# Output projection of the mixer: scheduling of the attention half, storage of the normalised convolution halves, and storage of the split FFN operands

A Trainium2 kernel in Tile, reviewed for correctness before it was run.

## The reference

~~~python
import math
import jax, jax.numpy as jnp
from jax import lax
import numpy as np
D_MODEL = 1024
BATCH = 1
SEQ = 1024
DEPTH = 2
N_META = 16
D_MIX = D_MODEL
ATTN_WIDTH = D_MIX // 2
CONV_CH = D_MIX - ATTN_WIDTH
N_ATTN_HEADS = 4
V_HEAD_DIM = ATTN_WIDTH // N_ATTN_HEADS
HEAD_DIM = V_HEAD_DIM // 2
QK_WIDTH = N_ATTN_HEADS * 2 * HEAD_DIM
IN_WIDTH = 2 * QK_WIDTH + ATTN_WIDTH + 2 * CONV_CH
CONV_WIDTH = 31
D_FF = -(-8 * D_MODEL // (3 * 256)) * 256
ROPE_THETA = 10000.0
Q_BLOCK = 128
NORM_EPS = 1e-5
kernel_name = "hybrid_diffattn_conformer_conv_swiglu"
def rmsnorm(x, g):
    x32 = x.astype(jnp.float32)
    y = x32 * lax.rsqrt(jnp.mean(x32 * x32, axis=-1, keepdims=True) + NORM_EPS)
    return (y * g.astype(jnp.float32)).astype(x.dtype)
def layer_norm(x, g, b):
    x32 = x.astype(jnp.float32)
    mu = jnp.mean(x32, axis=-1, keepdims=True)
    xc = x32 - mu
    y = xc * lax.rsqrt(jnp.mean(xc * xc, axis=-1, keepdims=True) + NORM_EPS)
    return (y * g.astype(jnp.float32) + b.astype(jnp.float32)).astype(x.dtype)
def rope_tables(length, dtype):
    pos = jnp.arange(length, dtype=jnp.float32)
    inv = ROPE_THETA ** (-jnp.arange(0, HEAD_DIM, 2, dtype=jnp.float32) / HEAD_DIM)
    ang = pos[:, None] * inv[None, :]
    ang = jnp.concatenate([ang, ang], axis=-1)
    return jnp.cos(ang).astype(dtype), jnp.sin(ang).astype(dtype)
def apply_rope(t, cos, sin):
    c = cos[None, :, None, None, :]
    s = sin[None, :, None, None, :]
    t1, t2 = jnp.split(t, 2, axis=-1)
    return t * c + jnp.concatenate([-t2, t1], axis=-1) * s
def diff_attention(q, k, v, lam, sub_g, lam_init):
    B, L = q.shape[0], q.shape[1]
    n_blk = -(-L // Q_BLOCK)
    L_pad = n_blk * Q_BLOCK
    pad = L_pad - L
    q = jnp.pad(q, ((0, 0), (0, pad), (0, 0), (0, 0), (0, 0)))
    k = jnp.pad(k, ((0, 0), (0, pad), (0, 0), (0, 0), (0, 0)))
    v = jnp.pad(v, ((0, 0), (0, pad), (0, 0), (0, 0)))
    qb = q.reshape(B, n_blk, Q_BLOCK, N_ATTN_HEADS, 2, HEAD_DIM).transpose(1, 0, 2, 3, 4, 5)
    k_pos = jnp.arange(L_pad)
    scale = HEAD_DIM ** -0.5
    def one_block(args):
        q_blk, start = args
        s = jnp.einsum('bqhcd,bkhcd->bhcqk', q_blk, k).astype(jnp.float32) * scale
        q_pos = start + jnp.arange(Q_BLOCK)
        mask = k_pos[None, :] <= q_pos[:, None]
        s = jnp.where(mask, s, -jnp.inf)
        p = jax.nn.softmax(s, axis=-1)
        a = p[:, :, 0] - lam * p[:, :, 1]
        return jnp.einsum('bhqk,bkhe->bqhe', a.astype(v.dtype), v)
    starts = jnp.arange(n_blk) * Q_BLOCK
    o = lax.map(one_block, (qb, starts))
    o = o.transpose(1, 0, 2, 3, 4).reshape(B, L_pad, N_ATTN_HEADS, V_HEAD_DIM)[:, :L]
    o = rmsnorm(o, sub_g) * (1.0 - lam_init)
    return o.reshape(B, L, ATTN_WIDTH)
def conformer_conv(u, conv_w, conv_b, ln_g, ln_b):
    a, gate = jnp.split(u, 2, axis=-1)
    z = a * jax.nn.sigmoid(gate)
    z = lax.conv_general_dilated(
        z, conv_w[:, None, :], window_strides=(1,), padding=((CONV_WIDTH - 1, 0),),
        dimension_numbers=('NWC', 'WIO', 'NWC'), feature_group_count=CONV_CH)
    z = z + conv_b
    z = layer_norm(z, ln_g, ln_b)
    return jax.nn.silu(z)
def setup_inputs(seed: int = 0) -> dict:
    key = jax.random.key(seed)
    ks = jax.random.split(key, 20)
    f = jnp.float32
    nrm = lambda k, shape, s: jax.random.normal(k, shape, f) * s
    return {
        "x": nrm(ks[0], (BATCH, SEQ, D_MODEL), 1.0),
        "meta_tokens": nrm(ks[1], (N_META, D_MODEL), 1.0),
        "norm1_g": 1.0 + nrm(ks[2], (DEPTH, D_MODEL), 0.02),
        "w_in": nrm(ks[3], (DEPTH, D_MODEL, IN_WIDTH), D_MODEL ** -0.5),
        "b_glu": nrm(ks[4], (DEPTH, 2 * CONV_CH), 0.02),
        "conv_w": nrm(ks[5], (DEPTH, CONV_WIDTH, CONV_CH), CONV_WIDTH ** -0.5),
        "conv_b": nrm(ks[6], (DEPTH, CONV_CH), 0.02),
        "conv_ln_g": 1.0 + nrm(ks[7], (DEPTH, CONV_CH), 0.02),
        "conv_ln_b": nrm(ks[8], (DEPTH, CONV_CH), 0.02),
        "lam_q1": nrm(ks[9], (DEPTH, HEAD_DIM), 0.1),
        "lam_k1": nrm(ks[10], (DEPTH, HEAD_DIM), 0.1),
        "lam_q2": nrm(ks[11], (DEPTH, HEAD_DIM), 0.1),
        "lam_k2": nrm(ks[12], (DEPTH, HEAD_DIM), 0.1),
        "subln_g": 1.0 + nrm(ks[13], (DEPTH, V_HEAD_DIM), 0.02),
        "w_out": nrm(ks[14], (DEPTH, D_MIX, D_MODEL), D_MIX ** -0.5),
        "norm2_g": 1.0 + nrm(ks[15], (DEPTH, D_MODEL), 0.02),
        "w_gate_up": nrm(ks[16], (DEPTH, D_MODEL, 2 * D_FF), D_MODEL ** -0.5),
        "w_down": nrm(ks[17], (DEPTH, D_FF, D_MODEL), D_FF ** -0.5),
        "final_g": 1.0 + nrm(ks[18], (D_MODEL,), 0.02),
    }
def reference(x, meta_tokens, norm1_g, w_in, b_glu, conv_w, conv_b, conv_ln_g, conv_ln_b,
              lam_q1, lam_k1, lam_q2, lam_k2, subln_g, w_out, norm2_g, w_gate_up, w_down,
              final_g):
    B, S, D = x.shape
    meta = jnp.broadcast_to(meta_tokens[None].astype(x.dtype), (B, N_META, D))
    h = jnp.concatenate([meta, x], axis=1)
    L = S + N_META
    cos, sin = rope_tables(L, x.dtype)
    for l in range(DEPTH):
        lam_init = 0.8 - 0.6 * math.exp(-0.3 * l)
        hn = rmsnorm(h, norm1_g[l])
        proj = hn @ w_in[l]
        q, k, v, u = jnp.split(proj, [QK_WIDTH, 2 * QK_WIDTH, 2 * QK_WIDTH + ATTN_WIDTH], axis=-1)
        q = apply_rope(q.reshape(B, L, N_ATTN_HEADS, 2, HEAD_DIM), cos, sin)
        k = apply_rope(k.reshape(B, L, N_ATTN_HEADS, 2, HEAD_DIM), cos, sin)
        v = v.reshape(B, L, N_ATTN_HEADS, V_HEAD_DIM)
        lam = (jnp.exp(jnp.sum(lam_q1[l].astype(jnp.float32) * lam_k1[l].astype(jnp.float32)))
               - jnp.exp(jnp.sum(lam_q2[l].astype(jnp.float32) * lam_k2[l].astype(jnp.float32)))
               + lam_init)
        attn_out = diff_attention(q, k, v, lam, subln_g[l], lam_init)
        conv_out = conformer_conv(u + b_glu[l], conv_w[l], conv_b[l],
                                  conv_ln_g[l], conv_ln_b[l])
        h = h + jnp.concatenate([attn_out, conv_out], axis=-1) @ w_out[l]
        hn = rmsnorm(h, norm2_g[l])
        gate, up = jnp.split(hn @ w_gate_up[l], 2, axis=-1)
        h = h + (jax.nn.silu(gate) * up) @ w_down[l]
    h = rmsnorm(h, final_g)
    return h[:, N_META:]
_drawn_inputs = setup_inputs
def setup_inputs(seed=0):
    import zlib
    import numpy as np
    out = dict(_drawn_inputs(seed))
    spreads = {}
    factors = {'b_glu': 4.189,
     'conv_ln_g': 4.256,
     'conv_ln_b': 4.811,
     'lam_q1': 4.018,
     'subln_g': 3.867,
     'norm2_g': 3.143,
     'final_g': 2.916}
    for name, (base, spread) in spreads.items():
        noise = np.random.default_rng([zlib.crc32(name.encode()), seed]).standard_normal(out[name].shape)
        drawn = base * np.exp(spread * noise) if base else spread * noise
        out[name] = __import__('jax').numpy.asarray(drawn.astype(out[name].dtype))
    for name, factor in factors.items():
        out[name] = (out[name] * factor).astype(out[name].dtype)
    return out
~~~

## The kernel before

This version deadlocked:

~~~text
DeadlockException: Deadlock detected!
Tile S965_4936 (needed by I-4938, InstTensorTensor from kernel.py::231) is waiting for a slot of tag 'S' of pool 'sp' (bufs=15); all of that tag's slots are held by S867_4393, S868_4394, S869_4397, S870_4398, S871_4401, S872_4402, S873_4405, S874_4406, S956_4894, S958_4911, S960_4927, S961_4928, S962_4931, S963_4932, S964_4935.
Tile tr986_5065 (needed by I-5066, InstMatmult from kernel.py::221) is waiting for a slot of tag 'tr' of pool 'pp' (bufs=2); all of that tag's slots are held by tr975_4992, tr977_4994.
Tile pj995_5123 (needed by I-5124, InstMatmult from kernel.py::221) is waiting for a slot of tag 'pj' of pool 'pp' (bufs=3); all of that tag's slots are held by pj976_4993, pj978_4995, pj987_5080.
Tile w1019_5286 (needed by I-5288, InstActivation from kernel.py::230) is waiting for a slot of tag 'w' of pool 'wp' (bufs=16); all of that tag's slots are held by w1000_5161, w1006_5216, w1007_5217, w1015_5278, w1016_5280, w1017_5282, w1018_5284, w969_4945, w970_4946, w980_4998, w981_4999, w983_5013, w984_5014, w989_5096, w990_5097, w999_5160.
If the tiles on a line above must be live at the same time, raise bufs= for their tag or give some of them another tag.
  line 1089, in kernel: with tile.TileContext(nc) as tc:
~~~

Parts that the change does not touch are left out, as marked.

~~~python
import math
from contextlib import ExitStack
from itertools import chain
import numpy as np
import concourse.bass as bass
import concourse.tile as tile
from concourse import mybir
F32 = mybir.dt.float32
F32R = mybir.dt.float32r
BF16 = mybir.dt.bfloat16
AF = mybir.ActivationFunctionType
ALU = mybir.AluOpType
AX = mybir.AxisListType
P = 128
META = 16
L = 1040
D = 1024
KD = D // P
DEPTH = 2
NH = 4
HD = 64
CCH = 512
CW = 31
DFF = 2816
NF = DFF // P
EPS = 1e-5
GROUPS = ((3, 3, 3, 3, 3, 3, 4), (3, 3, 3, 3, 3, 3, 4))
NQ = 9
KCH = ((0, 400), (400, 912), (912, 1040))
CH0 = ((0, 272), (272, 656), (656, 1040))
CH1 = ((16, 528), (528, 1040))
HALVES = ((0, 528), (528, 1040))
CHF = ((16, 528), (528, 784), (784, 1040))
CHL = ((0, 352), (352, 696), (696, 1040))
SW = 1056
WB = 16
TW = 520
LA = 2
PRODS = ("a11", "s3", "s2", "s1", "a12", "a22", "s4")
OCN = (0, 4, 1, 5, 2, 6, 3, 7)
RA = 2.0
DVEJ = (0, 1)
BGSTEP = 2300.0
AHEAD = 1
CB = 2
SB = 15
PS_BUFS = {"pj": 3, "sc": 3, "tr": 2}
TB = 5
S8 = 8
NS = L // S8
PC = {}
# ... lines 52 to 60 left out
NPAR = _cols()
def key_chunks(n):
    m = -(-n // 512)
    b = [2 * (j * n // (2 * m)) for j in range(m)] + [n]
    return list(zip(b, b[1:]))
def tok(i):
    return (0, META) if i == 0 else (META + P * (i - 1), META + P * i)
def build(tc, xT, w_in, w_out, w_gu, w_down, params, lams, ctab, consts, tabs, outT):
    nc = tc.nc
    V, S, G, T_ = nc.vector, nc.scalar, nc.gpsimd, nc.tensor
    ctx = ExitStack()
    pool = lambda name, bufs, **kw: ctx.enter_context(tc.tile_pool(name=name, bufs=bufs, **kw))
# ... lines 73 to 83 left out
    def big(dt=F32):
        return sp.tile([P, SW], dt, tag="S", name=nm("S"), bufs=SB)
    def pair(dt=F32):
        return sp.tile([P, 2, L], dt, tag="ST", name=nm("ST"), bufs=2)
    def ptile():
        return sp.tile([P, L + 4], F32, tag="p", name=nm("p"), bufs=4)
# ... lines 90 to 92 left out
    def tmp(dt=F32):
        return tp.tile([P, TW], dt, tag="T", name=nm("T"), bufs=TB)
    def slot(dt=F32):
        return wp.tile([P, 4 * P], dt, tag="w", name=nm("w"), bufs=WB)
    phase = []
    def open_phase(name):
        phase.append(ExitStack())
        phase.append(phase[0].enter_context(tc.tile_pool(name=name, bufs=1, reuse_waits="tile")))
    def close_phase():
        phase.pop()
        phase.pop().close()
    def small(n=NQ):
        return tp.tile([P, 16], F32, tag="small", name=nm("s"), bufs=16)
    def ps(tag):
        return pp.tile([P, 512], F32, tag=tag, name=nm(tag), bufs=PS_BUFS[tag])
    par = cp.tile([P, NPAR], F32, name="par")
    con = cp.tile([P, 2 * P + 16], F32, name="con")
    ones = cp.tile([P, P], F32, name="ones")
    onem = cp.tile([P, P], F32, name="onem")
    hh = [hp.tile([P, L], F32R, name=f"hh{k}") for k in range(KD)]
    hl = [hp.tile([P, L], F32R, name=f"hl{k}") for k in range(KD)]
# ... lines 114 to 144 left out
    def spread(rc, blocks=range(NQ), out=None):
        r = big() if out is None else out
        for k0, k1 in KCH:
            bl = [i for i in blocks if k0 <= tok(i)[0] < k1]
# ... lines 149 to 152 left out
            for i in bl:
                a, b = tok(i)
                n_ = b - a
                V.tensor_scalar(dg[:n_, a - k0:b - k0], ident[:n_, :n_], rc[:n_, i:i + 1], None, op0=ALU.mult)
                T_.matmul(pb[:, a - k0:b - k0], lhsT=ones[:n_, :], rhs=dg[:n_, a - k0:b - k0],
                          start=True, stop=True)
            lo, hi = tok(bl[0])[0], tok(bl[-1])[1]
            S.activation(r[:, lo:hi], pb[:, lo - k0:hi - k0], AF.Copy)
        return r
    mhalf = cp.tile([P, 16], F32, name="mhalf")
    S.activation(mhalf, ones[:, :16], AF.Copy, scale=-0.5)
    def wsplit(src, kn, scale=None, where=None):
        w = []
        for b0 in range(0, kn, 4):
            b1 = min(kn, b0 + 4)
            n = (b1 - b0) * P
            raw = slot()
            rw = raw[:, :n]
            nc.sync.dma_start(rw, src[:, b0:b1, :].rearrange("p k n -> p (k n)"))
            if where is None:
                hi, lo = slot(F32R)[:, :n], slot(F32R)[:, :n]
            else:
                hi, lo = where[:, b0 * P:b1 * P], where[:, (kn + b0) * P:(kn + b1) * P]
            if scale is None:
                S.activation(hi, rw, AF.Copy)
                V.tensor_tensor(lo, rw, hi.bitcast(F32), op=ALU.subtract)
            else:
                S.activation(hi, rw, AF.Copy, scale=scale)
                V.scalar_tensor_tensor(lo, rw, scale, hi.bitcast(F32), op0=ALU.mult, op1=ALU.subtract)
            w += [(hi[:, k * P:(k + 1) * P], lo[:, k * P:(k + 1) * P]) for k in range(b1 - b0)]
        return w
    plan, made = [], {}
    def make_plan(sub_ts):
        for l in range(DEPTH):
            for b in range(20):
                plan.append((("in", l, b), (w_in[l, b], KD), False))
            oa = lambda n: plan.append((("oa", l, n), (w_out[l, n, :, 0:4, :], 4, sub_ts[l]), False))
            for n in range(KD - 1):
                oa(n)
            for n in OCN:
                if n == KD - 1:
                    oa(n)
                plan.append((("oc", l, n), (w_out[l, n, :, 4:8, :], 4), False))
            f0 = 0
            for gi, gn in enumerate(GROUPS[l]):
                for n in range(KD):
                    end = l == DEPTH - 1 and gi == len(GROUPS[l]) - 1
                    plan.append((("dn", l, gi, n), (w_down[l, n, :, f0:f0 + gn, :], gn), end and n >= 4))
                f0 += gn
    made_n = [0]
    def make(i):
        while made_n[0] <= i:
            k, args, own = plan[made_n[0]]
            made[k] = wsplit(*args, where=big(F32R) if own else None)
            made_n[0] += 1
    def fetch(*key):
        i = [p[0] for p in plan].index(key)
        make(i)
        j = i + AHEAD
        if j < len(plan) and not (plan[j][0][0] == "dn" and plan[j][0][3] == 0):
            make(j)
        return made.pop(key)
    def prefetch(*key):
        make([p[0] for p in plan].index(key))
    def mm3(out, w, xs, c0, c1):
        n = len(xs)
        for q, (wi, xi) in enumerate(((0, 0), (0, 1), (1, 0))):
            for k in range(n):
                T_.matmul(out, lhsT=w[k][wi], rhs=xs[k][xi][:, c0:c1],
                          start=(q == 0 and k == 0), stop=(q == 2 and k == n - 1))
    def mm3_some(out, w, xs, c0, c1, ks, first, last):
        for k in ks:
            for q, (wi, xi) in enumerate(((0, 0), (0, 1), (1, 0))):
                T_.matmul(out, lhsT=w[k][wi], rhs=xs[k][xi][:, c0:c1],
                          start=(first and q == 0 and k == ks[0]), stop=(last and q == 2 and k == ks[-1]))
    hs = list(zip(hh, hl))
    def split(hi, lo, src):
        S.activation(hi, src, AF.Copy)
        V.tensor_tensor(lo, src, hi.bitcast(F32), op=ALU.subtract)
    def gsplit(hi, lo, src, g):
        S.activation(hi, src, AF.Copy, scale=g)
        V.scalar_tensor_tensor(lo, src, g, hi.bitcast(F32), op0=ALU.mult, op1=ALU.subtract)
    def tt(o, a, b, op):
        V.tensor_tensor(o, a, b, op=op)
    bg, credit = [], [0.0]
    def tick(c):
        credit[0] += c
        while credit[0] >= BGSTEP:
            credit[0] -= BGSTEP
            if bg:
                bg.pop(0)()
    def flush():
        while bg:
            bg.pop(0)()
    def weave(main, filler, ratio):
        tm = tf = 0.0
# ... lines 249 to 265 left out
    def make_pads():
        pads[:] = [[phase[1].tile([P, P], F32, tag=f"pad{i}{j}", name=nm("pad")) for j in range(2)]
# ... lines 268 to 273 left out
    def project_qk(l, h, cosr, sinr, st, pre=None):
        if pre is None:
            wa = fetch("in", l, 3 * h)
            wb = fetch("in", l, 3 * h + 1)
        else:
            done = []
            for c0, c1 in CH0:
                done.append((ps("pj"), ps("tr")))
            lag = 2
            steps = [(i, k + lag * i) for i in range(2) for k in range(KD)]
            for i, k in sorted(steps, key=lambda t: (t[1], t[0])):
                k -= lag * i
                for q, (x, y) in enumerate(((0, 0), (0, 1), (1, 0))):
                    if True:
                        for c, (c0, c1) in enumerate(CH0):
                            T_.matmul(done[c][i][:, :c1 - c0], lhsT=pre[i][k][x],
                                      rhs=hs[k][y][:, c0:c1], start=(k == 0 and q == 0),
                                      stop=(k == KD - 1 and q == 2))
        st += [pair(F32R) for _ in range(2)]
        if pre is not None:
            ab = [big(), big()]
            for c, (c0, c1) in enumerate(CH0):
                for i in range(2):
                    S.activation(ab[i][:, c0:c1], done[c][i][:, :c1 - c0], AF.Copy)
        for c, (c0, c1) in enumerate(CH0):
            n = c1 - c0
            if pre is None:
                pa, pb = ps("pj"), ps("pj" if h else "tr")
                mm3(pa[:, :n], wa, hs, c0, c1)
            else:
                pa, pb = ab[0][:, c0:c1], ab[1][:, c0:c1]
# ... lines 305 to 308 left out
            if pre is None:
                mm3(pb[:, :n], wb, hs, c0, c1)
            tt(t[2][:, :n], pb[:, :n], sinr[:, c0:c1], ALU.mult)
            tt(t[3][:, :n], pb[:, :n], cosr[:, c0:c1], ALU.mult)
            tt(t[0][:, :n], t[0][:, :n], t[2][:, :n], ALU.subtract)
            tt(t[1][:, :n], t[1][:, :n], t[3][:, :n], ALU.add)
            for x in range(2):
                split(st[0][:, x, c0:c1], st[1][:, x, c0:c1], t[x][:, :n])
            yield 10 * n
    def make_stacks(st):
        stacks = []
        for c in range(2):
# ... lines 321 to 323 left out
            for parts in (((0, q), (1, q)), ((0, k), (0, k)), ((1, k), (1, k))):
                s = big(F32R)
                for j, (x, rows) in enumerate(parts):
                    nc.sync.dma_start(s[64 * j:64 * j + 64, :L].bitcast(F32), st[x][rows].bitcast(F32))
# ... lines 328 to 330 left out
    def project_v(l, h, rcol, out):
        wv = fetch("in", l, 3 * h + 2)
        v0 = padded(0)
        vv = big()
        out += [v0, vv]
        def turn(vT, c0, c1):
# ... lines 337 to 349 left out
        for c0, c1 in CH0:
            pv = ps("pj")
            mm3(pv[:, :c1 - c0], wv, hs, c0, c1)
            vT = tmp()
            S.activation(vT[:, :c1 - c0], pv[:, :c1 - c0], AF.Copy)
# ... lines 355 to 359 left out
    def attention(l, h, stacks, v0, vv, nlam, cats, fin):
        q0 = 1 if l == DEPTH - 1 else 0
        oall = big()
        o0 = phase[1].tile([META, P], F32, tag="o0", name=nm("o0"), bufs=2)
        ss = small()
# ... lines 365 to 367 left out
        def scores(i):
# ... lines 369 to 371 left out
            for c in range(2):
# ... lines 373 to 375 left out
                for k0, k1 in key_chunks(qb):
                    n = k1 - k0
                    pc = ps("sc")
                    T_.matmul(pc[:sz, :n], lhsT=qs[:, qa:qb], rhs=kk[:, k0:k1], start=True, stop=False)
                    T_.matmul(pc[:sz, :n], lhsT=qs[:, qa:qb], rhs=kl[:, k0:k1], start=False, stop=True)
                    e = min(k1, qa)
                    if e > k0:
# ... lines 383 to 396 left out
        def turn(i, a):
# ... lines 398 to 401 left out
            for g, ge in gs:
# ... lines 403 to 410 left out
                aT = phase[1].tile([P, 512], F32, tag="aT", name=nm("aT"), bufs=3)
# ... lines 412 to 418 left out
        def values(i, blocks):
            qa, qb = tok(i)
            sz = qb - qa
            po = ps("tr")
            for j, (lh, rh) in enumerate(blocks):
                T_.matmul(po[:sz, :P], lhsT=lh, rhs=rh, start=(j == 0), stop=(j == len(blocks) - 1))
            dst = o0[:, :] if i == 0 else oall[:, (i - 1) * P:i * P]
            S.activation(dst, po[:sz, :P], AF.Copy)
            S.activation(po[:sz, :P], po[:sz, :P], AF.Square, accum_out=ss[:sz, i:i + 1])
        prev = None
        for i in range(q0, NQ):
# ... lines 430 to 441 left out
        yield 220 * NQ
        fin.append((q0, ss, zz[0], o0, oall, cats))
    def finalize(q0, ss, z0, o0, oall, cats):
        r0 = small()
        V.reciprocal(r0[:, :NQ], z0[:, :NQ])
        cat = big()
        cats.append(cat)
        f = small()
        tt(f[:, :NQ], r0[:, :NQ], r0[:, :NQ], ALU.mult)
# ... lines 451 to 455 left out
        for k0, k1 in KCH:
            pc = ps("tr")
            s0 = k0
            for i in range(q0, NQ):
                a, b = tok(i)
                if a < k0 or a >= k1:
                    continue
                n = b - a
# ... lines 464 to 469 left out
    def glu(l, j, rs, out):
        z = big()
        ct = None
        if j not in DVEJ:
            ct = phase[1].tile([P, 320], F32, tag="ct", name=nm("ct"), bufs=2)
            nc.sync.dma_start(ct, ctab[l, j])
        out.append((z, ct))
        if j in DVEJ:
            ph = lambda c0, c1: z[:, c0:c1].rearrange("p (n s) -> p n s", s=S8)
        else:
            ph = lambda c0, c1: z[:, :L].rearrange("p (s n) -> p n s", s=S8)[:, c0 // S8:c1 // S8, :]
        ns = lambda t, n: t[:, :n].rearrange("p (n s) -> p n s", s=S8)
        w = fetch("in", l, 12 + 2 * j)
        for c0, c1 in CH0:
            n = c1 - c0
            pa = ps("pj")
            mm3(pa[:, :n], w, hs, c0, c1)
            tt(ph(c0, c1), ns(pa, n), ns(rs[:, c0:c1], n), ALU.mult)
            yield 10 * n
        w = fetch("in", l, 13 + 2 * j)
        for c0, c1 in CH0:
            n = c1 - c0
            pg = ps("pj")
            mm3(pg[:, :n], w, hs, c0, c1)
            t = tmp()
            tt(t[:, :n], pg[:, :n], rs[:, c0:c1], ALU.mult)
# ... lines 496 to 499 left out
    def conv_dve(l, j, z, out):
        y = big()
        cw = lambda o: col("cw", l, (CW - 1 - o) * 4 + j)
        bg.append(lambda: V.tensor_scalar(y[:, :L], z[:, :L], cw(0), col("cb", l, j), op0=ALU.mult, op1=ALU.add))
        for o in range(1, CW):
            bg.append(lambda o=o: V.scalar_tensor_tensor(y[:, o:L], z[:, :L - o], cw(o), y[:, o:L],
                                                         op0=ALU.mult, op1=ALU.add))
        bg.append(lambda: S.activation(z[:, :L].rearrange("p (s n) -> p n s", s=S8),
                                       y[:, :L].rearrange("p (n s) -> p n s", s=S8), AF.Copy))
        out[j] = z
    def conv(l, j, z, ct, out):
        xf = big()
        xv = xf.rearrange("p (g n) -> p g n", g=8)
        V.memset(xv[:, :, 0:2], 0.0)
        for g in range(8):
            nc.sync.dma_start(xv[:, g, 2:2 + NS],
                              z[16 * g:16 * g + 16, :L].rearrange("c (s n) -> c s n", s=S8))
        y = big()
        out[j] = y
        py = None
        for g in range(8):
            w = phase[1].tile([P, 5 * P], F32, tag="cw", name=nm("cw"), bufs=CB)
# ... lines 522 to 532 left out
            yield 1085
            if g % 3 == 2 or g == 7:
                g0 = g - g % 3
                ysb = tmp()
                S.activation(ysb[:, :o + NS], py[:, :o + NS], AF.Copy)
                for gg in range(g0, g + 1):
                    nc.sync.dma_start(y[16 * gg:16 * gg + 16, :L].rearrange("c (r n) -> c r n", r=S8),
                                      ysb[:, (gg - g0) * NS:(gg - g0 + 1) * NS])
        S.activation(y[:, :L], y[:, :L], AF.Identity, bias=col("cb", l, j))
        yield 0
    def conv_norm(l, ys, cats):
        sq = big()
        for c0, c1 in CHL:
            n = c1 - c0
            pm = ps("sc")
            for j in range(4):
                T_.matmul(pm[:, :n], lhsT=onem, rhs=ys[j][:, c0:c1], start=(j == 0), stop=(j == 3))
            for j in range(4):
                tt(ys[j][:, c0:c1], ys[j][:, c0:c1], pm[:, :n], ALU.subtract)
                accum_sq(sq, j == 0, ys[j][:, c0:c1], c0, c1)
            yield 2400
        rc = rsqrt_cols(sq, CCH)
        yield 3000
        r = spread(rc)
        yield 1500
        for j in range(4):
            tt(ys[j][:, :L], ys[j][:, :L], r[:, :L], ALU.mult)
            c = big()
            S.activation(c[:, :L].rearrange("p (n s) -> p s n", s=S8),
                         ys[j][:, :L].rearrange("p (s n) -> p s n", s=S8), AF.Silu,
                         scale=col("lg", l, j), bias=col("lb", l, j))
            ys[j] = c
            yield 2000
        for j in range(4):
            hi, lo = big(F32R), big(F32R)
            split(hi[:, :L], lo[:, :L], ys[j][:, :L])
            cats.append((hi, lo))
        yield 0
    nlams, subs = [], []
    def small_params(l):
        lam_init = 0.8 - 0.6 * math.exp(-0.3 * l)
        lt = tmp()
        nc.sync.dma_start(lt[:, :4 * HD], lams[l])
        lq = lt[:, :4 * HD].rearrange("p (a b d) -> p a b d", a=2, b=2)
        le = small()
        tt(lq[:, :, 0, :], lq[:, :, 0, :], lq[:, :, 1, :], ALU.mult)
        V.tensor_reduce(le[:, 0:2], lq[:, :, 0, :], op=ALU.add, axis=AX.X)
        S.activation(le[:, 2:4], le[:, 0:2], AF.Exp)
        nlam_t = nlams[l]
        V.scalar_tensor_tensor(nlam_t, le[:, 3:4], -lam_init, le[:, 2:3], op0=ALU.add, op1=ALU.subtract)
        sub_t = subs[l]
        V.tensor_scalar(sub_t, col("sub", l), 1.0 - lam_init, None, op0=ALU.mult)
    xraw = big()
    nc.sync.dma_start(xraw[:, :L], xT[0])
    for l in range(DEPTH):
        nlams.append(cp.tile([P, 1], F32, name=nm("nlam")))
        subs.append(cp.tile([P, 1], F32, name=nm("subs")))
    make_plan(subs)
    for l in range(DEPTH):
        open_phase(f"mix{l}")
        make_pads()
        last = l == DEPTH - 1
        chunks = CH1 if last else CH0
        if l == 0:
            hsrc = [xT[n] for n in range(KD)]
            hsave = [dp.tile([P, L], F32, name=f"hs{n}") for n in range(KD)]
        else:
            hsrc = hsave
        pre = None
        if l == 0:
            raws = []
            pre = []
            sqacc = big()
            for k in range(KD):
                if k in (0, 2):
                    pre.append(fetch("in", 0, k // 2))
                raw = big() if k else xraw
                raws.append(raw)
                if k:
                    nc.sync.dma_start(raw[:, :L], xT[k])
                gsplit(hh[k], hl[k], raw[:, :L], col("g1", 0, k))
                for c0, c1 in HALVES:
                    t = raw[:, c0:c1]
# ... lines 616 to 620 left out
        rs = spread(rcol)
        cosr, sinr = big(), big()
        for t, i in ((cosr, 0), (sinr, 1)):
            nc.sync.dma_start(t[:, :L], tabs[i])
        for c0, c1 in CH0:
            for t in (cosr, sinr):
                tt(t[:, c0:c1], t[:, c0:c1], rs[:, c0:c1], ALU.mult)
        acats, ccats, ys, zs = [], [], [None] * 4, []
        no = [0]
        def wout_attn(n):
            w = fetch("oa", l, n)
            t = acc[n]
            for c0, c1 in chunks:
                po = ps(("pj", "tr")[no[0] % 2])
                no[0] += 1
                mm3(po[:, :c1 - c0], w, acats, c0, c1)
                tt(t[:, c0:c1], po[:, :c1 - c0], t[:, c0:c1], ALU.add)
                yield 5 * (c1 - c0)
        def glus(js):
            for j in js:
                yield from glu(l, j, rs, zs)
                if j in DVEJ:
                    conv_dve(l, j, zs[j][0], ys)
        st, vs = [], []
        drain(project_qk(l, 0, cosr, sinr, st, pre))
        if l == 0:
            for i in range(DEPTH):
                small_params(i)
        cats, fin = [], []
        for h in range(NH):
            stacks = make_stacks(st)
            vs = []
            drain(project_v(l, h, rcol, vs))
            if fin:
                finalize(*fin.pop())
            st = []
            if h + 2 == NH:
                fill, ratio = chain(project_qk(l, h + 1, cosr, sinr, st), glus((0,))), RA
            elif h + 1 < NH:
                fill, ratio = project_qk(l, h + 1, cosr, sinr, st), 1.3
            else:
                fill, ratio = glus((1, 2)), 1.8
            weave(attention(l, h, stacks, *vs, nlams[l], cats, fin), fill, ratio)
            drain(fill)
        fill = glus((3,))
        drain_n(fill, 2)
        finalize(*fin.pop())
        weave(conv(l, 2, *zs[2], ys), fill, 2.4)
        drain(fill)
        for cat in cats:
            hi, lo = big(F32R), big(F32R)
            a = chunks[0][0]
            split(hi[:, a:L], lo[:, a:L], cat[:, a:L])
            acats.append((hi, lo))
        acc = accs()
        for n in range(KD):
            nc.sync.dma_start(acc[n][:, chunks[0][0]:], hsrc[n][:, chunks[0][0]:])
        fill = chain(wout_attn(0), wout_attn(1))
        weave(conv(l, 3, *zs[3], ys), fill, 1.6)
        drain(fill)
        flush()
        fill = chain(*[wout_attn(n) for n in range(2, KD - 1)])
        weave(conv_norm(l, ys, ccats), fill, 1.0)
        drain(fill)
        t0 = chunks[0][0]
        H = (L - t0) // 2
        half = ((t0, t0 + H), (t0 + H, L))
        sub = ((0, H),) if H <= 512 else ((0, H // 2), (H // 2, H))
        sqacc = big()
        homes = hh + hl
        xc = {q: [None] * 4 for q in PRODS}
        def forms(k):
            (a0, a1), (b0, b1) = half
            x, y = acc[k], acc[k + 4]
            g, e = col("g2", l, k), col("g2", l, k + 4)
            stt = lambda o, a, sc, b, op: V.scalar_tensor_tensor(o, a, sc, b, op0=ALU.mult, op1=op)
            src = {"a11": (x[:, a0:a1], g), "a12": (y[:, a0:a1], e)}
            def new(q, sc=None):
                t = tmp()[:, :H]
                src[q] = (t, sc)
                return t
            def hi(q):
                t = homes.pop(0) if homes else big(F32R)
                xc[q][k] = (t[:, 0:H], t[:, TW:TW + H])
                a, sc = src[q]
                S.activation(xc[q][k][0], a, AF.Copy, **({} if sc is None else {"scale": sc}))
            def lo(q):
                h, t = xc[q][k]
                a, sc = src[q]
                if sc is None:
                    tt(t, a, h.bitcast(F32), ALU.subtract)
                else:
                    stt(t, a, sc, h.bitcast(F32), ALU.subtract)
            hi("a11")
            d = new("s1", g)
            tt(d, x[:, b0:b1], x[:, a0:a1], ALU.subtract)
            hi("s1")
            lo("a11")
            yield
            lo("s1")
            yield "second"
            s4 = new("s4")
            S.activation(s4, y[:, b0:b1], AF.Copy, scale=e)
            s3 = new("s3")
            stt(s3, x[:, b0:b1], g, s4, ALU.subtract)
            hi("s3")
            s2 = new("s2")
            stt(s2, d, g, s4, ALU.subtract)
            hi("s2")
            lo("s3")
            yield
            hi("a12")
            s1 = new("a22")
            stt(s1, y[:, a0:a1], e, s2, ALU.add)
            lo("s2")
            yield
            hi("a22")
            hi("s4")
            lo("a12")
            yield
            lo("a22")
            lo("s4")
            yield
        def squares(n):
# ... lines 745 to 754 left out
        def hilo(j, q, src):
            hi, lo = slot(F32R), slot(F32R)
            split(hi, lo, src)
            made7[j, q] = (hi, lo)
        def prep(j, q):
            if j not in raws:
# ... lines 761 to 784 left out
                hilo(j, q, x)
                del raws[j]
        steps = [(j, q) for j in range(NF) for q in PRODS]
        nprep = [0]
        def ahead(i):
            while nprep[0] < min(len(steps), i + 1):
                j, q = steps[nprep[0]]
                prep(j, q)
                if q == "s1" and j + 1 < NF:
                    load7(j + 1)
                nprep[0] += 1
        def product(outs, j, q, first):
            w = made7.pop((j, q))
            for c, (s0, s1) in enumerate(sub):
                for p, (wi, xi) in enumerate(((0, 0), (0, 1), (1, 0))):
                    for k in range(4):
                        T_.matmul(outs[c][:, :s1 - s0], lhsT=w[wi][:, k * P:(k + 1) * P],
                                  rhs=xc[q][k][xi][:, s0:s1], start=(first and p == 0 and k == 0),
                                  stop=(p == 2 and k == 3), skip_group_check=True)
        todo, first, second = [], [], []
        def some(n, form=True):
            while n and (todo or (form and (first or second))):
                q = (second or first or todo) if form else todo
                x = next(q[0], 0)
                if x == 0:
                    q.pop(0)
                    continue
                if x == "second":
                    halves.append(q.pop(0))
                n -= 1
        halves = []
        row = lambda: ps(("pj", "tr")[no[0] % 2])
        outs = [(n, c0, c1) for n in OCN for c0, c1 in chunks]
        ws, open_ = {}, []
        def rows_of(n):
            if n not in ws:
                if n == KD - 1:
                    ws[n] = fetch("oa", l, n) + fetch("oc", l, n)
                else:
                    ws[n] = fetch("oc", l, n)
            return ws[n]
        for n, c0, c1 in outs[:4]:
            open_.append(row())
            no[0] += 1
        for k in range(4):
            for po, (n, c0, c1) in zip(open_, outs):
                mm3_some(po[:, :c1 - c0], rows_of(n), ccats, c0, c1, [k], k == 0, k == 3)
        for i, n in enumerate(OCN):
            w = rows_of(n)
            t = acc[n]
            for c0, c1 in chunks:
                if open_:
                    po = open_.pop(0)
                else:
                    po = row()
                    no[0] += 1
                    mm3(po[:, :c1 - c0], w, ccats if n < KD - 1 else acats + ccats, c0, c1)
                tt(t[:, c0:c1], po[:, :c1 - c0], t[:, c0:c1], ALU.add)
                some(1)
            del ws[n]
            if i == 4:
                ahead(1)
            if i % 2:
                while not halves:
                    some(1)
                second.append(halves.pop())
                todo += [squares(n - 4), squares(n)]
            else:
                first.append(forms(n))
        while second:
            some(1)
        ahead(2)
        close_phase()
        open_phase(f"ffn{l}")
        sb = [ps("sc") for _ in sub]
        for c, (s0, s1) in enumerate(sub):
            T_.matmul(sb[c][:, :s1 - s0], lhsT=xc["a11"][0][0][:, :P], rhs=xc["a11"][0][0][:, s0:s1],
                      start=True, stop=True)
        jobs, later, sq = [], [], [None]
        nd = [0]
        def down(gi, f0, gn, mids):
            end = gi == len(GROUPS[l]) - 1
            ws = {}
            if end:
                sq[0] = big()
            if end and last:
                order = [(n, [c]) for c in CHF for n in range(KD)]
                rf = big()
            else:
                order = [(n, chunks) for n in range(KD)]
            def settle(n, c0, c1, po):
                t = acc[n]
                tt(t[:, c0:c1], po[:, :c1 - c0], t[:, c0:c1], ALU.add)
                if end:
                    if not last:
                        gsplit(hh[n][:, c0:c1], hl[n][:, c0:c1], t[:, c0:c1], col("g1", l + 1, n))
                    accum_sq(sq[0], n == 0, t[:, c0:c1], c0, c1)
            outs = [(n, c) for n, cs in order for c in cs]
            owed = []
            def close(c):
                c0, c1 = c
                bl = range(1 + (c0 - META) // P, 1 + (c1 - META) // P)
                spread(rsqrt_cols(sq[0], D, bl), bl, rf)
                for m in range(KD):
                    t = acc[m]
                    V.scalar_tensor_tensor(t[:, c0:c1], t[:, c0:c1], col("fg", None, m), rf[:, c0:c1],
# ... lines 891 to 893 left out
            pos = []
            for n, (c0, c1) in outs[:early]:
                if n not in ws:
                    ws[n] = fetch("dn", l, gi, n)
                po = ps(("pj", "tr")[len(pos) % 2])
                pos.append(po)
                mm3_some(po[:, :c1 - c0], ws[n], mids, c0, c1, range(gn - 1), True, False)
            for (n, (c0, c1)), po in zip(outs, pos):
                mm3_some(po[:, :c1 - c0], ws[n], mids, c0, c1, [gn - 1], False, True)
                settle(n, c0, c1, po)
            for i, (n, (c0, c1)) in enumerate(outs):
                if i >= early:
                    if n not in ws:
                        ws[n] = fetch("dn", l, gi, n)
                    po = ps(("pj", "sc")[nd[0] % 2])
                    nd[0] += 1
                    mm3(po[:, :c1 - c0], ws[n], mids, c0, c1)
                    settle(n, c0, c1, po)
                if end and not last and c1 == L:
                    nc.sync.dma_start(hsave[n], acc[n])
                if end and last:
                    if owed and n == 2:
                        close(owed.pop())
                    if n == KD - 1:
                        owed.append((c0, c1))
            for c in owed:
# ... lines 920 to 923 left out
        for j in range(NF):
            gn = GROUPS[l][gi]
            m = len(mids)
            mh, ml = (big(F32R), big(F32R)) if m == 0 else (None, None) if m == 3 else [
                phase[1].tile([P, L], F32R, tag="m", name=nm("m"), bufs=4) for _ in range(2)]
            for q in PRODS:
# ... lines 930 to 941 left out
                elif q == "s2":
                    product(sb, j, q, False)
                    v0 = tmp()
                    for c, (s0, s1) in enumerate(sub):
                        S.activation(v0[:, s0:s1], sb[c][:, :s1 - s0], AF.Copy)
                elif q == "a12":
                    product(sa, j, q, False)
                    if j == 0:
                        rs = spread(rc, range(1 if last else 0, NQ))
# ... lines 951 to 954 left out
                elif q == "s1":
                    product(sb, j, q, False)
                    for c, (s0, s1) in enumerate(sub):
                        tt(v1[:, s0:s1], sb[c][:, :s1 - s0], v1[:, s0:s1], ALU.add)
                elif q == "a22":
                    product(sd, j, q, False)
                    tt(z0, z0, rs[:, half[0][0]:half[0][1]], ALU.mult)
                    for c, (s0, s1) in enumerate(sub):
                        tt(v0[:, s0:s1], sd[c][:, :s1 - s0], v0[:, s0:s1], ALU.add)
                    tt(z0, z0, v0[:, :H], ALU.mult)
                else:
                    product(sb, j, q, False)
                    z1 = tmp()[:, :H]
                    for c, (s0, s1) in enumerate(sub):
                        tt(z1[:, s0:s1], sb[c][:, :s1 - s0], rs[:, half[1][0] + s0:half[1][0] + s1], ALU.mult)
                    S.activation(z1, z1, AF.Silu)
                    if m == 3:
                        mh, ml = big(F32R), big(F32R)
                    split(mh[:, half[0][0]:half[0][1]], ml[:, half[0][0]:half[0][1]], z0)
                if q == "a11":
                    for f in later:
# ... lines 976 to 991 left out
            def finish(z1=z1, v1=v1, mh=mh, ml=ml):
                h0, h1 = half[1]
                tt(z1, z1, rs[:, h0:h1], ALU.mult)
                tt(z1, z1, v1[:, :H], ALU.mult)
                split(mh[:, h0:h1], ml[:, h0:h1], z1)
            later.append(finish)
            mids.append((mh, ml))
# ... lines 999 to 1010 left out
def _layout(i):
# ... lines 1012 to 1014 left out
    x = np.concatenate([a["meta_tokens"], a["x"][0]], axis=0)
    out = {"xT": c(x.T.reshape(KD, P, L))}
    blk = lambda w: w.reshape(w.shape[0], -1, P, w.shape[2])
    wi = a["w_in"]
    cols = []
# ... lines 1020 to 1029 left out
    wi = wi[:, :, np.concatenate(cols)]
    nb = lambda w: c(blk(w).reshape(DEPTH, -1, P, w.shape[2] // P, P).transpose(0, 3, 2, 1, 4))
    out["w_in"] = nb(wi)
    out["w_out"] = nb(a["w_out"])
    gu = nb(a["w_gate_up"])
    out["w_gu"] = c(gu.reshape(DEPTH, 2, NF, P, KD, P).transpose(0, 2, 1, 3, 4, 5))
    out["w_down"] = nb(a["w_down"])
    par = np.zeros((P, NPAR), f)
    put = lambda name, l, v: par.__setitem__((slice(None), slice(PC[name, l], PC[name, l] + v.shape[1])), v)
    pk = lambda v: v.reshape(-1, P).T
    lams = []
# ... lines 1041 to 1072 left out
    tab = np.tile(tab, (1, 4, 1))
# ... lines 1074 to 1076 left out
_ORDER = ("xT", "w_in", "w_out", "w_gu", "w_down", "params", "lams", "ctab", "consts", "tabs")
def kernel(**inputs):
# ... lines 1079 to 1083 left out
    for name in _ORDER:
        arr = np.ascontiguousarray(lay[name])
        arrays[f"in_{name}"] = arr
        args.append(nc.dram_tensor(f"in_{name}", arr.shape, mybir.dt.from_np(arr.dtype), kind="ExternalInput").ap())
    args.append(nc.dram_tensor("out_T", (KD, P, L - META), F32, kind="ExternalOutput").ap())
# ... lines 1089 to 1094 left out
~~~

## The change

The change takes pressure off the 15 slots of tag `S`, which the previous version exhausted inside `conv_norm`. All eight attention-side output projections now run before or beside `conv_norm`, so the `acats` tiles are released before the convolution-side projections begin. The high and low parts of the convolution output move into the persistent `hl` tiles, which are idle once the last GLU has run. The 28 split FFN operands then take the `hh` tiles first, twelve `S` tiles next and the `hl` tiles last.

~~~diff
--- before.py
+++ after.py
@@ -185,14 +185,11 @@
     def make_plan(sub_ts):
         for l in range(DEPTH):
             for b in range(20):
                 plan.append((("in", l, b), (w_in[l, b], KD), False))
-            oa = lambda n: plan.append((("oa", l, n), (w_out[l, n, :, 0:4, :], 4, sub_ts[l]), False))
-            for n in range(KD - 1):
-                oa(n)
+            for n in range(KD):
+                plan.append((("oa", l, n), (w_out[l, n, :, 0:4, :], 4, sub_ts[l]), False))
             for n in OCN:
-                if n == KD - 1:
-                    oa(n)
                 plan.append((("oc", l, n), (w_out[l, n, :, 4:8, :], 4), False))
             f0 = 0
             for gi, gn in enumerate(GROUPS[l]):
                 for n in range(KD):
@@ -563,11 +560,10 @@
                          scale=col("lg", l, j), bias=col("lb", l, j))
             ys[j] = c
             yield 2000
         for j in range(4):
-            hi, lo = big(F32R), big(F32R)
-            split(hi[:, :L], lo[:, :L], ys[j][:, :L])
-            cats.append((hi, lo))
+            split(hl[2 * j], hl[2 * j + 1], ys[j][:, :L])
+            cats.append((hl[2 * j], hl[2 * j + 1]))
         yield 0
     nlams, subs = [], []
     def small_params(l):
         lam_init = 0.8 - 0.6 * math.exp(-0.3 * l)
@@ -678,17 +674,17 @@
         fill = chain(wout_attn(0), wout_attn(1))
         weave(conv(l, 3, *zs[3], ys), fill, 1.6)
         drain(fill)
         flush()
-        fill = chain(*[wout_attn(n) for n in range(2, KD - 1)])
+        fill = chain(*[wout_attn(n) for n in range(2, KD)])
         weave(conv_norm(l, ys, ccats), fill, 1.0)
         drain(fill)
         t0 = chunks[0][0]
         H = (L - t0) // 2
         half = ((t0, t0 + H), (t0 + H, L))
         sub = ((0, H),) if H <= 512 else ((0, H // 2), (H // 2, H))
         sqacc = big()
-        homes = hh + hl
+        homes = hh + [None] * 12 + hl
         xc = {q: [None] * 4 for q in PRODS}
         def forms(k):
             (a0, a1), (b0, b1) = half
             x, y = acc[k], acc[k + 4]
@@ -699,9 +695,9 @@
                 t = tmp()[:, :H]
                 src[q] = (t, sc)
                 return t
             def hi(q):
-                t = homes.pop(0) if homes else big(F32R)
+                t = homes.pop(0) or big(F32R)
                 xc[q][k] = (t[:, 0:H], t[:, TW:TW + H])
                 a, sc = src[q]
                 S.activation(xc[q][k][0], a, AF.Copy, **({} if sc is None else {"scale": sc}))
             def lo(q):
@@ -814,32 +810,29 @@
                 n -= 1
         halves = []
         row = lambda: ps(("pj", "tr")[no[0] % 2])
         outs = [(n, c0, c1) for n in OCN for c0, c1 in chunks]
-        ws, open_ = {}, []
+        ws, opened = {}, []
         def rows_of(n):
             if n not in ws:
-                if n == KD - 1:
-                    ws[n] = fetch("oa", l, n) + fetch("oc", l, n)
-                else:
-                    ws[n] = fetch("oc", l, n)
+                ws[n] = fetch("oc", l, n)
             return ws[n]
         for n, c0, c1 in outs[:4]:
-            open_.append(row())
+            opened.append(row())
             no[0] += 1
         for k in range(4):
-            for po, (n, c0, c1) in zip(open_, outs):
+            for po, (n, c0, c1) in zip(opened, outs):
                 mm3_some(po[:, :c1 - c0], rows_of(n), ccats, c0, c1, [k], k == 0, k == 3)
         for i, n in enumerate(OCN):
             w = rows_of(n)
             t = acc[n]
             for c0, c1 in chunks:
-                if open_:
-                    po = open_.pop(0)
+                if opened:
+                    po = opened.pop(0)
                 else:
                     po = row()
                     no[0] += 1
-                    mm3(po[:, :c1 - c0], w, ccats if n < KD - 1 else acats + ccats, c0, c1)
+                    mm3(po[:, :c1 - c0], w, ccats, c0, c1)
                 tt(t[:, c0:c1], po[:, :c1 - c0], t[:, c0:c1], ALU.add)
                 some(1)
             del ws[n]
             if i == 4:
~~~

## The check

The check is the build for the chip, then a run in the instruction-level simulator with its race detector on. The run must end, and the outputs must be finite and agree with the reference within bounds. The ways it can end:

A. it passes
B. a data race: two accesses to the same memory (SBUF, PSUM or DRAM) that nothing orders, a PSUM bank conflict among them
C. a semaphore race: a wait that different increments can meet, or an increment or clear that is not ordered with a wait and can change what the wait sees
D. deadlock or hang: instructions wait on each other for ever, whether the build finds the cycle, the simulator stops, or the run times out
E. NaN or inf turns up in an output or on the way
F. wrong values: finite, but they differ from the reference by more than the check allows
G. a read of memory that was never written or still holds another tile's data, or an access out of bounds
H. the build refuses the kernel: no space, an operand or instruction that the hardware rules do not allow, or a check of the builder such as low-precision accumulation
I. the chip stops the program with an error

## The review, before the run

**Slots of tag `S`.** The old deadlock can be reproduced by counting. At `split` for j=2 there were 8 `acats` tiles, 2 remaining `c` tiles and 6 hi/lo tiles, which is 16 against 15.
- In the new `conv_norm` the peak is 8 `acats`, 4 `ys`, `r` and one `c`, which is 14.
- In the tail it is `sqacc` plus twelve `big(F32R)`, which is 13, because `wout_attn(7)` is drained before it.
- In the FFN there are still twelve `S` operands, so `rs` and the first `mh, ml` bring it to 15, as before.
- At the last j, of the twelve operands only k=1's `s4` still occupies an `S` slot when `m == 3` asks for two.

No deadlock is found.

**Weight plan.** The plan order is oa 0..7, then oc in `OCN` order, and the fetches follow it. The `w` tag holds less than before, since n=7 no longer needs two weight sets at once.

**PSUM.** `opened` holds four rows, two `pj` and two `tr`, as before. Each group is closed and evacuated by `tt`.

**`hl` as home of `ccats`, write side.** `split(hl[2 * j], hl[2 * j + 1], ys[j][:, :L])` comes after every `glu` has been drained, so no projection of this layer still needs the old `hl`. Shapes agree at L=1040. For `forms`, `TW + H` is at most 1040, which fits.

**`hl` reused by `forms`.** This is the place that deserves the least trust. `ccats` must survive until the last `mm3(po[:, :c1 - c0], w, ccats, c0, c1)`, which is n=7 at i=7. `homes = hh + [None] * 12 + hl` makes entry 20 (counting from 0) `hl[0]`. Nothing ties that pop to the end of the loop, so the pops have to be counted.

One `forms(k)` takes homes in this order: `a11`, `s1` | (none, "second") | `s3`, `s2` | `a12` | `a22`, `s4` | (none).

Layer 0 has three chunks, so `some(1)` runs three times per i:
- i=0: the queues are empty; `forms(0)` is queued afterwards.
- i=1: entries 0,1; then "second"; then nothing.
- i=2: entries 2,3; 4; 5,6.
- i=3: the last step of `forms(0)`; entries 7,8; "second".
- i=4: entries 9,10; 11; 12,13.
- i=5: the last step of `forms(1)`; entries 14,15; "second".
- i=6: entries 16,17; 18; **19,20**.

After the third chunk of n=3, `hi("s4")` of k=2 therefore takes entry 20. It writes s4 over `hl[0][:, 0:520]`, which is the high part of `ccats[0]`. Three complete `forms` need 21 homes, and only 20 precede `hl`.

The n=7 products come next in program order:
- Chunk 0:272 reads s4 in place of the first 128 convolution channels.
- `lo("s4")` then writes `hl[0][:, 520:1040]`, so chunk 272:656 is wrong too.
- `forms(3)` then takes `hl[1]` and `hl[2]`, so chunk 656:1040 reads the residuals of s4 and a11.

The dependences are tracked in program order, so the matmul simply waits for the new contents. The access is ordered and initialised, so no race or stale-read check objects.

Layer 1 has two chunks. There entry 20 is popped after the first chunk of n=7 and writes columns 0:512, while the remaining chunk reads 528:1040. That layer escapes.

**Size of the error.** 128 of the 512 convolution inputs to output channels 896..1023 are replaced for every token of layer 0. With weights near 1/32 and values of a few units, the error is around one unit, comparable with `h`. It then passes through the FFN and layer 1. No tolerance meant for this fp32-style split arithmetic would admit it. The values stay finite.

**Other points.** `homes.pop(0) or big(F32R)` relies on a tile being truthy, which is a small risk at build. The 28 entries match 7×4 pops, so the list does not run out.

Chances: A 4, B 1, C 1, D 6, E 1, F 84, G 1, H 2, I 0.

Forecast: F

## The result

The version gave wrong values.

~~~text
output 0 (1, 1024, 1024): relative error 4.605e-01 (under 2e-2 is asked for); farthest at (0, 31, 1008): 5.188360214233398 for -5.010431289672852
~~~

## The repair

A later version passed the same check. Against the failing version:

~~~diff
--- before.py
+++ after.py
@@ -555,20 +555,21 @@
         for j in range(4):
             tt(ys[j][:, :L], ys[j][:, :L], r[:, :L], ALU.mult)
             c = big()
             S.activation(c[:, :L].rearrange("p (n s) -> p s n", s=S8),
                          ys[j][:, :L].rearrange("p (s n) -> p s n", s=S8), AF.Silu,
                          scale=col("lg", l, j), bias=col("lb", l, j))
             ys[j] = c
             yield 2000
         for j in range(4):
-            split(hl[2 * j], hl[2 * j + 1], ys[j][:, :L])
-            cats.append((hl[2 * j], hl[2 * j + 1]))
+            hi, lo = (hl[2 * j], hl[2 * j + 1]) if j < 3 else (big(F32R)[:, :L], big(F32R)[:, :L])
+            split(hi, lo, ys[j][:, :L])
+            cats.append((hi, lo))
         yield 0
     nlams, subs = [], []
     def small_params(l):
         lam_init = 0.8 - 0.6 * math.exp(-0.3 * l)
         lt = tmp()
         nc.sync.dma_start(lt[:, :4 * HD], lams[l])
         lq = lt[:, :4 * HD].rearrange("p (a b d) -> p a b d", a=2, b=2)
         le = small()
         tt(lq[:, :, 0, :], lq[:, :, 0, :], lq[:, :, 1, :], ALU.mult)
@@ -677,19 +678,19 @@
         flush()
         fill = chain(*[wout_attn(n) for n in range(2, KD)])
         weave(conv_norm(l, ys, ccats), fill, 1.0)
         drain(fill)
         t0 = chunks[0][0]
         H = (L - t0) // 2
         half = ((t0, t0 + H), (t0 + H, L))
         sub = ((0, H),) if H <= 512 else ((0, H // 2), (H // 2, H))
         sqacc = big()
-        homes = hh + [None] * 12 + hl
+        homes = hh + [None] * 12 + hl[6:] + hl[:6]
         xc = {q: [None] * 4 for q in PRODS}
         def forms(k):
             (a0, a1), (b0, b1) = half
             x, y = acc[k], acc[k + 4]
             g, e = col("g2", l, k), col("g2", l, k + 4)
             stt = lambda o, a, sc, b, op: V.scalar_tensor_tensor(o, a, sc, b, op0=ALU.mult, op1=op)
             src = {"a11": (x[:, a0:a1], g), "a12": (y[:, a0:a1], e)}
             def new(q, sc=None):
                 t = tmp()[:, :H]
@@ -704,37 +705,36 @@
                 h, t = xc[q][k]
                 a, sc = src[q]
                 if sc is None:
                     tt(t, a, h.bitcast(F32), ALU.subtract)
                 else:
                     stt(t, a, sc, h.bitcast(F32), ALU.subtract)
             hi("a11")
             d = new("s1", g)
             tt(d, x[:, b0:b1], x[:, a0:a1], ALU.subtract)
-            hi("s1")
             lo("a11")
-            yield
-            lo("s1")
             yield "second"
             s4 = new("s4")
             S.activation(s4, y[:, b0:b1], AF.Copy, scale=e)
             s3 = new("s3")
             stt(s3, x[:, b0:b1], g, s4, ALU.subtract)
             hi("s3")
             s2 = new("s2")
             stt(s2, d, g, s4, ALU.subtract)
             hi("s2")
             lo("s3")
             yield
-            hi("a12")
+            hi("s1")
             s1 = new("a22")
             stt(s1, y[:, a0:a1], e, s2, ALU.add)
             lo("s2")
+            hi("a12")
+            lo("s1")
             yield
             hi("a22")
             hi("s4")
             lo("a12")
             yield
             lo("a22")
             lo("s4")
             yield
         def squares(n):
~~~

## Which parts matter

Each of these was run through the same check:

- only the part of the repair at lines 564 to 565 (from `split(hl[2 * j], hl[2 * j + 1], ys[j][:, :L])`) of the failing version: gave wrong values, as before
- only the part of the repair at lines 686 to 686 (from `homes = hh + [None] * 12 + hl`) of the failing version: gave wrong values, as before
- only the part of the repair at lines 732 to 732 (from `yield`) of the failing version: was refused by the build ("IndexError: pop from empty list /   line 850, in build: some(1) /   line 806, in some: x = next(q[0], 0)")
- the repair without its part at lines 564 to 565 (from `split(hl[2 * j], hl[2 * j + 1], ys[j][:, :L])`) of the failing version: gave wrong values, as before
- the repair without its part at lines 686 to 686 (from `homes = hh + [None] * 12 + hl`) of the failing version: gave wrong values, as before
- the repair without its part at lines 713 to 716 (from `hi("s1")`) of the failing version: was refused by the build ("IndexError: pop from empty list /   line 851, in build: some(1) /   line 807, in some: x = next(q[0], 0)")

## Why

**The fault.** `split(hl[2 * j], hl[2 * j + 1], ys[j][:, :L])` puts the convolution operands `ccats` into all eight `hl` tiles. They are read until the last `mm3(po[:, :c1 - c0], w, ccats, c0, c1)`, which is n=7 at i=7 of `OCN`. `homes = hh + [None] * 12 + hl` makes entry 20, counted from 0, `hl[0]`. Unless the columns written and read happen to be apart, no more than 20 homes may be popped before the last product, and nothing enforces that.

**The count.** One `forms(k)` pops seven homes: `a11, s1`, then `s3, s2`, then `a12`, then `a22, s4`. Layer 0 has three chunks, so `some(1)` runs three times per i.
- `forms(0)` takes entries 0–6, over i=1 and i=2.
- `forms(1)` takes 7–13, over i=3 and i=4.
- `forms(2)` takes 14 and 15 at i=5, and 16 to 20 at i=6.

So after the third chunk of n=3, `hi("s4")` of k=2 writes `hl[0][:, 0:520]`, one output block too early. The n=7 products then read as follows:
- Chunk 0:272 uses s4 as the high part of `ccats[0]`.
- `lo("s4")` writes `hl[0][:, 520:1040]`, and chunk 272:656 reads both halves of s4.
- `forms(3)` takes `hl[1]` and `hl[2]`. Chunk 656:1040 reads the residuals of s4 and a11 as `ccats[0]`.

Every access is ordered and every byte is written, so only the comparison objects. The wrong sums go into channels 896..1023 of the residual stream and on through the FFN and layer 1. The farthest element, (0, 31, 1008), lies in that channel block. Its token is column 47, in chunk 0:272.

In layer 1, with two chunks, entry 20 is popped after the first chunk of n=7. It touches columns 0:512, and the remaining chunk reads 528:1040, so that layer's own products are untouched.

**What the repair does.** The operands of j=3 go back to `big` tiles, which frees `hl[6]` and `hl[7]`. The list `hl[6:] + hl[:6]` hands out those two free tiles first, as entries 20 and 21. Both edits are needed: either alone gave wrong values, and the repair without either gave wrong values. With only the first, entry 20 is still `hl[0]`. With only the second, entry 20 is `hl[6]`, which still holds `ccats[3]`.

The third part moves `hi("s1")` later and drops one `yield`. In layer 0 `forms(3)` then pops only entry 21 before the last chunk. Entries 22 to 27 are taken in `while second:`, after all products. Entry 20 is still popped at i=6, but it is now free. This is a cure: no live operand is overwritten.

**What the runs do not settle.** The two `IndexError` runs apply only some of the pieces of the reordering. One pops `a12` twice per k and the other pops `s1` twice, so 32 pops meet 28 entries. They show that those edits belong together, and nothing about the wrong values.

No run has the first two edits with the old order of `forms`. By the count, `hi("s1")` of k=3 would then write `hl[0][:, 0:520]` before a chunk that reads from column 656. That pair might therefore already be enough (not run), with the reordering only adding margin.

The other edits of the failing version, such as the plan order, `wout_attn(7)` beside `conv_norm` and the name `opened`, remain in the passing version.

## On a chip

Yes: the instructions themselves name `hl[0]` for s4 before the n=7 products read it, so correctly ordered execution on a chip would form the same wrong sums, with no error raised. This rests on the code; no chip run is shown.

## The review in hindsight

The forecast was right and named the mechanism. The deciding step was to refuse the order suggested by the list and count instead: "Nothing ties that pop to the end of the loop, so the pops have to be counted." The trip-by-trip table of `some(1)` calls then gave "Three complete `forms` need 21 homes, and only 20 precede `hl`".

The review also separated layer 0 from layer 1 by the chunk count and the column ranges. It explained why neither the race detector nor the stale-read check would speak. The farthest element, in channel 1008, falls inside the predicted block 896..1023. The two parts of the repair that were shown to be necessary change the two lines the review set against each other.

The size of the error was only a rough estimate, but the measured 4.605e-01 supports its conclusion. No real flaw is seen.

## What to carry to other kernels

When a persistent buffer is lent to one producer and also stands in a free list for another, count the pops up to the last read of the first use, with the real chunk counts of each layer. Putting such buffers last in the list is by itself no protection when a generator is advanced between the reads. Dependence tracking keeps such a reuse ordered and initialised, so here only the comparison with the reference showed it. A repair may need both a free buffer and a list that hands it out at the right entry: here either edit alone still gave wrong values.
